# A change to a kernel

A Trainium2 kernel in raw Bass. Each change is traced through the code before it is run; then its result is given, and at the end why.

## The inputs

From the reference program:

~~~python
D_MODEL = 1024
BATCH = 1
SEQ = 256
DEPTH = 1
CHUNK = 64
N_META = 16
SB_BLOCK = 128
HEAD_DIM = 64
SB_HEADS = D_MODEL // 128
RW_HEADS = D_MODEL // 128
C_SB = SB_HEADS * HEAD_DIM
C_RW = RW_HEADS * HEAD_DIM
W_LORA = 64
A_LORA = 64
V_LORA = 32
G_LORA = 160
RW_COLS = 3 * C_RW + W_LORA + A_LORA + G_LORA
IN_COLS = 3 * C_SB + RW_COLS + 2 * D_MODEL
FFN_HIDDEN = ((8 * D_MODEL // 3 + 255) // 256) * 256
RMS_EPS = 1e-6
GN_EPS = 64e-5
GDN_HEADS = 4
GDN_DK = 128
GDN_DV = 128
HG_HEADS = 4
HG_DK = 128
HG_DV = 128
GDN_QK = GDN_HEADS * GDN_DK
GDN_V = GDN_HEADS * GDN_DV
HG_K = HG_HEADS * HG_DK
HG_V = HG_HEADS * HG_DV
D_MIX = GDN_V + HG_V
D_IN = 2 * GDN_QK + 2 * GDN_V + 2 * GDN_HEADS + 2 * HG_K + 2 * HG_V
CONV_K = 4
N_EXPERTS = 64
N_GROUPS = 8
TOPK_GROUPS = 4
TOP_K = 8
D_EXPERT = 256
D_SHARED = 256
ROUTE_SCALE = 2.5
MOE_BLOCK = 128
EPS = 1e-6
_drawn_inputs = setup_inputs
def setup_inputs(seed=0):
    out = dict(first_inputs(seed))
    for name, value in second_inputs(seed + 1).items():
        if name != "x":
            out[name + "_2"] = value
    return out
def setup_inputs(seed=0):
    import zlib
    import numpy as np
    out = dict(_drawn_inputs(seed))
    spreads = {}
    factors = {'ln_x_b': 2.996,
     'norm1_w_2': 4.291,
     'gdn_norm_w_2': 24.953,
     'hg_lb_2': 6.467,
     'hg_norm_w_2': 20.785,
     'final_norm_w_2': 8.74,
     'w_up': 2.712,
     'a0': 3.073,
     'norm2_w_2': 8.0,
     'router_bias_2': 6.68}
    for name, (base, spread) in spreads.items():
        noise = np.random.default_rng([zlib.crc32(name.encode()), seed]).standard_normal(out[name].shape)
        drawn = base * np.exp(spread * noise) if base else spread * noise
        out[name] = __import__('jax').numpy.asarray(drawn.astype(out[name].dtype))
    for name, factor in factors.items():
        out[name] = (out[name] * factor).astype(out[name].dtype)
    return out
~~~

## The kernel

This version passes the check below. Parts that the changes do not touch are left out, as marked.

~~~python
import numpy as np
import concourse.bass as bass
from concourse import mybir
from contextlib import ExitStack, nullcontext
F32 = mybir.dt.float32
F32R = mybir.dt.float32r
ALU = mybir.AluOpType
ACT = mybir.ActivationFunctionType
AX = mybir.AxisListType
P = 128
D = 1024
KD = D // P
# ... lines 13 to 15 left out
HEADS, DH = 8, 64
C = HEADS * DH
# ... lines 18 to 23 left out
T2 = SEQ
GH = 4
# ... lines 26 to 36 left out
    def __init__(self, nc, ctx, name, after=None):
        self.name = name
        self.sem = ctx.enter_context(nc.semaphore(name)) if after is None else after.sem
        self.first = self.value = 0 if after is None else after.value
    def count(self, n):
        return self.first + n
    def on(self, instruction, by=1):
        instruction.then_inc(self.sem, by)
        self.value += by
        return self.value
# ... lines 47 to 49 left out
    def take(self, *shape):
        n = int(np.prod(shape))
        view = self.view(self.at, *shape)
        self.at += n
        assert self.at <= self.end, (self.at, self.end)
        return view
# ... lines 56 to 77 left out
def build(nc, a, out):
    ctx = ExitStack()
    with ctx:
# ... lines 81 to 84 left out
        ring = ring_stack.enter_context(nc.sbuf_tensor("weight_ring", [P, RING, SLOT], F32))
# ... lines 86 to 92 left out
        bank = [ctx.enter_context(nc.psum_tensor(f"bank{i}", [P, 512], F32)) for i in range(8)]
# ... lines 94 to 96 left out
        ones = mem.take(P)
# ... lines 98 to 109 left out
        eps_rms, eps_gn, one_col = mem.take(1), mem.take(1), mem.take(1)
# ... lines 111 to 119 left out
        def param(name, i=0):
            if name in ROWS0:
                r = ROWS0[name][0] + i
                return vec0[:, r:r + 1]
            r = ROWS1[name][0] + i
            return vec1[:, r:r + 1]
        pe_s = Signal(nc, ctx, "tensor_done")
        act_s = Signal(nc, ctx, "scalar_done")
        dve_s = Signal(nc, ctx, "vector_done")
        pool_s = Signal(nc, ctx, "gpsimd_done")
# ... lines 130 to 133 left out
        V, S, G, T = nc.vector, nc.scalar, nc.gpsimd, nc.tensor
# ... lines 135 to 164 left out
        for n, (_, _, parts) in enumerate(plan):
# ... lines 166 to 218 left out
                def _(sp):
                    load_slots(sp, first_slot + n_slots + RING)
                    if "sp" in between:
                        between["sp"](sp)
# ... lines 223 to 265 left out
                    def _(pool):
                        between["pool"](pool)
# ... lines 268 to 342 left out
        def put_in(engine, m, psum):
            w = tiles[m][2]
            if m == 0:
                engine.wait_ge(s_x1rs.sem, 2)
            if m < 4:
                return V.scalar_tensor_tensor(out=qT[:, m, :], in0=psum, scalar=DH ** -0.5, in1=rstd1, op0=ALU.mult, op1=ALU.mult)
            dst = (kT[:, m - 4, 0:T1] if m < 8 else vT[:, m - 8, :] if m < 12
# ... lines 350 to 395 left out
        with nc.Block() as block:
# ... lines 397 to 450 left out
            def _(pool):
                def step(instruction):
                    pool.wait_ge(pool_s.sem, pool_s.on(instruction))
# ... lines 454 to 509 left out
            def _(pe):
                pe.wait_ge(pool_s.sem, 3)
# ... lines 512 to 532 left out
        with nc.Block() as block:
            @block.gpsimd
            def _(pool):
                pool_s.on(G.memset(v_tok[:, 2, :], 0.0))
            @block.tensor
            def _(pe):
                for i, n in enumerate(NT_TOK):
                    for j in range(CT):
                        t = T.transpose(bank[i][0:n, j * P:j * P + P], vT[:, j, i * P:i * P + n], ident)
                    pe_s.on(t)
            @block.vector
            def _(dve):
                dve.wait_ge(pool_s.sem, pool_s.value)
                for i, n in enumerate(NT_TOK):
                    dve.wait_ge(pe_s.sem, pe_s.value - 2 + i)
                    dve_s.on(V.tensor_copy(v_tok[0:n, i, :], bank[i][0:n, :]))
# ... lines 549 to 559 left out
        with nc.Block() as block:
            @block.tensor
            def _(pe):
# ... lines 563 to 570 left out
                def sums(h):
# ... lines 572 to 575 left out
                    for i in range(3):
                        c, q0, n = SEG[i]
                        m = T.matmul(bank[b][:, c:c + n], tri, sp_[h][:, c:c + n], start=True, stop=(i == 2))
                        for i2 in range(i + 1, 3):
                            c2, q2, n2 = SEG[i2]
                            o = c + q2 - q0
                            T.matmul(bank[b][:, o:o + n2], ones, sp_[h][:, c2:c2 + n2], start=False, stop=(i2 == 2))
# ... lines 583 to 599 left out
            def _(act):
                for h in range(HEADS):
                    act.wait_ge(s_abs.sem, h + 1)
                    s_exp.on(S.activation(sp_[h], sp_[h], ACT.Exp))
                for h in range(HEADS):
                    act.wait_ge(s_exp.sem, h + 1)
                    s_ln.on(S.activation(sp_[h], sp_[h], ACT.Ln, bias=one_col))
                for h in range(HEADS):
                    act.wait_ge(s_la.sem, h + 1)
                    s_att.on(S.activation(zm[h], zm[h], ACT.Exp))
# ... lines 610 to 636 left out
        MODC, ROUND = 512, 32
        s_ada = Signal(nc, ctx, "modulation_pieces_used")
        s_ada_row = Signal(nc, ctx, "modulation_rows_copied")
        s_ada_turn = Signal(nc, ctx, "modulation_rows_turned")
# ... lines 641 to 644 left out
        for n in range(3 * ROUND):
            i = (n % ROUND) % ADA_SLOTS[n // ROUND]
            ada_in_slot[i] += 16
            ada_arrived.append(ada_in_slot[i])
        def ada_load(sp, slots, n):
            i = (n % ROUND) % len(slots)
            if n % ROUND >= len(slots):
                sp.wait_ge(s_ada.sem, n - len(slots) + 1)
            cb, k = n // KD, n % KD
            ada_ready[i].on(sp.dma_start(slots[i], a["w_ada_2"][0][k * P:k * P + P, cb * MODC:cb * MODC + MODC]), 16)
        def ada_use(pe, slots, n, rows):
            i, c, k = (n % ROUND) % len(slots), (n // KD) % 4, n % KD
            pe.wait_ge(ada_ready[i].sem, ada_arrived[n])
            for j in range(4):
                mm = T.matmul(rows[32 * j:32 * j + 32, c * P:c * P + P], csil[:, k, :].broadcast_to([P, 32]),
                              slots[i][:, j * P:j * P + P], start=(k == 0), stop=(k == KD - 1), skip_group_check=True)
            s_ada.on(mm)
        def ada_copy(act, slots, r, rows):
            act.wait_ge(s_ada.sem, ROUND * (r + 1))
            s_ada_row.on(S.activation(slots[0], rows[:, :], ACT.Copy))
        def ada_turn(pe, slots, r, turned):
            pe.wait_ge(s_ada_row.sem, r + 1)
            for c in range(4):
                t = T.transpose(turned[:, c * P:c * P + P], slots[0][:, c * P:c * P + P], ident)
            s_ada_turn.on(t)
        def ada_add(dve, r, turned):
            dve.wait_ge(s_ada_turn.sem, r + 1)
            c0 = ROWS1["b_ada_2"][0] + 16 * r
            s_mod.on(V.tensor_tensor(mod[:, 16 * r:16 * r + 16].rearrange("p (c j) -> p c j", j=4),
                                     turned[:, :].rearrange("p (c j r) -> p c j r", c=4, j=4)[:, :, :, 0],
                                     vec1[:, c0:c0 + 16].rearrange("p (c j) -> p c j", j=4), ALU.add))
# ... lines 676 to 689 left out
        ada_w = [mr.take(MODC) for _ in range(3)]
# ... lines 691 to 694 left out
        with nc.Block() as block:
            @block.sync
            def _(sp):
                for n in range(ROUND):
                    ada_load(sp, ada_w, n)
            @block.gpsimd
            def _(pool):
                for ap in (vS[:, :, 0:CH], vS[:, :, CH + T1:CH + T1P], Q2[:, :, NCH - 1, :, :], K2[:, :, NCH - 1, :, :]):
                    pool.wait_ge(pool_s.sem, pool_s.on(G.memset(ap, 0.0)))
            @block.vector
            def _(dve):
                for first, count, dst in ((0, 4, lambda j: sh[:, j, :]), (4, 4, lambda j: sh[:, 4 + j, :]),
# ... lines 707 to 714 left out
                    for j in range(count):
                        dve_s.on(V.scalar_tensor_tensor(out=dst(j), in0=diff[:, j, :], scalar=param("mu_rw", first + j),
                                                        in1=raw[:, first + j, 1:1 + T1], op0=ALU.mult, op1=ALU.add))
            @block.scalar
            def _(act):
                act.wait_ge(dve_s.sem, dve_s.value)
                act_s.on(S.activation(sh[0:64, 8, :], sh[0:64, 8, :], ACT.Tanh))
                n = act_s.on(S.activation(g_in, g_in, ACT.Sigmoid))
            @block.tensor
            def _(pe):
                for n in range(9):
                    ada_use(pe, ada_w, n, bank[7])
# ... lines 727 to 733 left out
                for n in range(9, 14):
                    ada_use(pe, ada_w, n, bank[7])
            @block.scalar
            def _(act):
                for m in range(CT):
                    act.wait_ge(pe_s.sem, pe_s.value - 7 + m)
                    act_s.on(S.activation(ld[:, m, 0:T1], bank[m][:, 0:T1], ACT.Sigmoid, bias=param("w0", m)))
                for m in range(CT):
                    act.wait_ge(pe_s.sem, pe_s.value - 3 + m)
                    act_s.on(S.activation(rate[:, m, :], bank[(4, 5, 6, 0)[m]][:, 0:T1], ACT.Sigmoid, bias=param("a0", m)))
            @block.vector
            def _(dve):
                dve.wait_ge(dve_s.sem, dve_s.value)
                for j in range(CT):
                    n = dve_s.on(V.tensor_scalar(kk[:, j, :], sh[:, 4 + j, :], param("k_k", j), None, ALU.mult))
# ... lines 749 to 759 left out
            def _(pe):
# ... lines 761 to 764 left out
                for n in range(14, ROUND):
                    ada_use(pe, ada_w, n, bank[7])
                ada_turn(pe, ada_w, 0, bank[6])
            @block.scalar
            def _(act):
                act.wait_ge(dve_s.sem, dve_s.value)
                act_s.on(S.activation(e_pos, c_sum, ACT.Exp))
                act_s.on(S.activation(e_neg, c_sum, ACT.Exp, scale=-1.0))
                act_s.on(S.activation(ld, ld, ACT.Exp))
            @block.vector
            def _(dve):
                exps = act_s.value
                rates = exps - 3
                for j in range(CT):
                    dve.wait_ge(pe_s.sem, pe_s.value - 3 + j)
                    n = dve_s.on(V.tensor_scalar(grow[:, j, :], bank[j][:, 0:T1], 1e-24, None, ALU.max))
            @block.scalar
            def _(act):
                act.wait_ge(dve_s.sem, dve_s.value)
                act.wait_ge(act_s.sem, act_s.on(S.activation(grow, grow, ACT.Ln)))
                act_s.on(S.activation(grow, grow, ACT.Exp, scale=-0.5))
            @block.vector
            def _(dve):
# ... lines 788 to 799 left out
                for dst, i, x, e in ((Q2, 0, kk, ld), (Q2, 1, sh[:, 0:4, :], e_pos), (K2, 0, rate, e_neg), (K2, 1, work, e_neg)):
                    dve_s.on(V.tensor_tensor(dst[:, :, 0:NCH - 1, i, :], chunks(x, NCH - 1), chunks(e, NCH - 1), ALU.mult))
                    dve.wait_ge(pool_s.sem, pool_s.value)
# ... lines 803 to 805 left out
            def _(act):
                ada_copy(act, ada_w, 0, bank[7])
# ... lines 808 to 858 left out
            def _(act):
                for ch in range(NCH):
                    act.wait_ge(pe_s.sem, pe0 + 2 * NCH + ch + 1)
                    for par in range(2):
                        act_s.on(S.activation(K2tok[:, ch * CT:ch * CT + CT, 64 * par:64 * par + 64],
                                              bank[4 + (2 * ch + par) % 4][:, 0:CT * 64].rearrange("p (a b) -> p a b", b=64), ACT.Copy))
        four = lambda b: b[:, 0:CT * CH].rearrange("p (a b) -> p a b", b=CH)
        group = lambda g: slice(CT * g, CT * g + CT)
        with nc.Block() as block:
            dve0, pe0, act0 = dve_s.value, pe_s.value, act_s.value
            @block.gpsimd
            def _(pool):
                for n in range(6):
                    for half in HALF:
                        pool.wait_ge(pool_s.sem, pool_s.on(G.tensor_copy(low2[half, n, :], lower[n][half, half])))
# ... lines 874 to 882 left out
            def _(act):
                for g in range(NCH):
                    act.wait_ge(pe_s.sem, pe0 + g + 1)
                    act_s.on(S.activation(L[:, group(g), :], four(bank[g]), ACT.Copy))
            @block.vector
            def _(dve):
                dve.wait_ge(pool_s.sem, pool_s.value)
# ... lines 890 to 903 left out
            def _(act):
                for g in range(NCH):
                    act.wait_ge(pe_s.sem, pe0 + NCH + g + 1)
                    act_s.on(S.activation(Xs[:, group(g), :], four(bank[g]), ACT.Copy))
# ... lines 908 to 917 left out
        updates = [sum(2 if keep_t[k] else 1 for k in range(i + 1)) for i in range(len(todo))]
# ... lines 919 to 969 left out
            def _(act):
                for i in range(len(todo)):
                    act.wait_ge(s_w.sem, i + 1)
                    if i >= 2:
                        act.wait_ge(s_xw.sem, i - 1)
                    s_wc.on(S.activation(WWs[:, i % 2], four(bank[i % 2]), ACT.Copy))
# ... lines 976 to 1115 left out
        dev, sq, gnr = mg.take(CT, T1), mg.take(CT, T1), mg.take(CT, T1)
# ... lines 1117 to 1119 left out
            def _(pe):
                for j in range(CT):
                    pe_s.on(T.matmul(bank[j][:, 0:T1], blk64, y_rw[:, j, :], start=True, stop=True))
                for j in range(CT):
                    pe_s.on(T.matmul(bank[4 + j][:, 0:T1], blk64, rk[:, j, :], start=True, stop=True))
# ... lines 1125 to 1145 left out
            def _(act):
                for j in range(CT):
                    act.wait_ge(pe_s.sem, pe0 + 8 + j + 1)
                    act_s.on(S.activation(gnr[:, j, :], bank[j][:, 0:T1], ACT.Ln, bias=eps_gn, scale=1.0 / DH))
                act.wait_ge(act_s.sem, act_s.value)
                act_s.on(S.activation(gnr, gnr, ACT.Exp, scale=-0.5))
# ... lines 1152 to 1216 left out
        def merge(engine, m, psum):
# ... lines 1218 to 1220 left out
            if m < 3 * KD:
                engine.wait_ge(act_s.sem, gates0 + j + 1)
# ... lines 1223 to 1225 left out
            engine.wait_ge(act_s.sem, gates0 + KD + j + 1)
            engine.wait_ge(s_mix.sem, s_mix.on(V.tensor_tensor(merged[:, j, :], psum, gates[:, KD + j, :], ALU.mult)))
            engine.wait_ge(dve_s.sem, parts0 + j + 1)
# ... lines 1229 to 1270 left out
        LOW = KD * T2 + 12 * (3 + T2) + 5 * GH * T2
# ... lines 1272 to 1279 left out
        gate_a, f_b, i_b, q_b, gate_b = (proj_b[:, i] for i in range(5))
        o_all = view(LOW, KD, T2)
# ... lines 1282 to 1310 left out
        s_x2lo = Signal(nc, ctx, "second_x_lo_ready", after=s_ryc)
        s_bahi = Signal(nc, ctx, "beta_gate_weights_split", after=s_st)
        s_strsq = Signal(nc, ctx, "stream_out_squares", after=s_state)
        s_stracc = Signal(nc, ctx, "stream_out_squares_added", after=s_lm)
# ... lines 1315 to 1318 left out
        block = ffn_stack.enter_context(nc.Block())
        @block.sync
        def _(sp):
            load_slots(sp, W_IN2 + RING)
# ... lines 1323 to 1412 left out
        def _(pool):
# ... lines 1414 to 1421 left out
            for j in range(1, KD):
                pool.wait_ge(s_strsq.sem, s_strsq.count(j + 1))
                if j > 1:
                    pool.wait_ge(s_stracc.sem, s_stracc.count(j - 1))
# ... lines 1426 to 1451 left out
        def second_norm_act(act):
# ... lines 1453 to 1460 left out
            act.wait_ge(pool_s.sem, pool_marks["eps"])
# ... lines 1462 to 1465 left out
        def put_in2(engine, m, psum):
            dst = raw2[:, m, 3:3 + T2] if m < 12 else proj_b[:, (m - 12) // 4, m % 4, :]
# ... lines 1468 to 1473 left out
        gcB = m2.take(GH, T2)
# ... lines 1475 to 1480 left out
        ada_w2 = [m2.take(MODC) for _ in range(6)]
# ... lines 1482 to 1484 left out
        two = lambda b: b[:, :].rearrange("p (a b) -> p a b", b=T2)
# ... lines 1486 to 1505 left out
        def front_pe(pe, m):
# ... lines 1507 to 1522 left out
            if m == 16:
                pe.wait_ge(s_stracc.sem, s_stracc.count(KD - 1))
# ... lines 1525 to 1541 left out
        def front_act(act, m):
# ... lines 1543 to 1549 left out
            if 8 <= m < 12:
                for j in (2 * m - 16, 2 * m - 15):
                    if j == 0:
                        act.wait_ge(s_x2lo.sem, s_x2lo.count(KD))
# ... lines 1554 to 1576 left out
        def front_dve(dve, m):
            if 3 <= m <= 18 and m % 3 == 0:
                p = m // 3 - 1
                if p == 0:
                    dve.wait_ge(pool_s.sem, pool_marks["pad"])
# ... lines 1582 to 1663 left out
        WW2 = m2b.take(2, 4, P)
# ... lines 1665 to 1680 left out
            def _(sp):
                for n in range(ROUND, ROUND + 22):
                    ada_load(sp, ada_w2, n)
# ... lines 1684 to 1739 left out
                dve.wait_ge(dve_s.sem, marks["cut"])
# ... lines 1741 to 1743 left out
            def _(pe):
                pe.wait_ge(dve_s.sem, marks["n2"])
                for q in range(2):
                    for i in range(4):
                        t = T.transpose(bank[q][:, i * P:i * P + P], X2[:, 4 * q + i, :], ident)
                    pe_s.on(t)
# ... lines 1750 to 1761 left out
            def _(act):
                for q in range(2):
                    act.wait_ge(pe_s.sem, marks["turned"] + q)
                    act.wait_ge(dve_s.sem, marks["lower", q])
                    act_s.on(S.activation(L2[:, 4 * q:4 * q + 4, :], pair(bank[q]), ACT.Copy))
            @block.gpsimd
            def _(pool):
                pool_s.on(G.memset(Tm2[0:64, :, 0:64], 0.0))
                pool.wait_ge(dve_s.sem, marks["cut"])
                pool.wait_ge(pe_s.sem, marks["turned"] + 1)
                pool_s.on(G.memset(X2, 0.0))
# ... lines 1773 to 1879 left out
        s_gate_p = Signal(nc, ctx, "branch_inputs_turned", after=s_far2c)
# ... lines 1881 to 1884 left out
        with nc.Block() as block:
            @block.sync
            def _(sp):
                for n in range(ROUND + 22, ROUND + 30):
                    ada_load(sp, ada_w2, n)
            def pieces(pe, at):
                for n in range(ROUND + 16 + at, ROUND + 18 + at):
                    ada_use(pe, ada_w2, n, bank[7])
            def turn(pe, q):
# ... lines 1894 to 1896 left out
                s_gate_p.on(t)
            def turned(act, q):
                act.wait_ge(s_gate_p.sem, s_gate_p.count(q + 1))
# ... lines 1900 to 1909 left out
            def _(pe):
                turn(pe, 0)
            @block.tensor
            def _(pe):
                pe.wait_ge(dve_s.sem, marks["rhs"])
                for h in range(GH):
                    mm = T.matmul(bank[0][:, h * P:h * P + P], X2[:, 2 * h, :], RR[:, h, :], start=True, stop=True)
                pe_s.on(mm)
            @block.scalar
            def _(act):
                act.wait_ge(pe_s.sem, pe_s.value)
                act_s.on(S.activation(vn[:, 0:4, :], pair(bank[0]), ACT.Copy))
                s_gate_a.on(S.activation(kB, f_b, ACT.Sigmoid, scale=-1.0))
                act.wait_ge(s_gate_a.sem, s_gate_a.count(1))
                s_gate_a.on(S.activation(f_b, f_b, ACT.Sigmoid))
            @block.tensor
            def _(pe):
                pieces(pe, 0)
# ... lines 1928 to 1935 left out
            def _(act):
                act.wait_ge(pe_s.sem, pe_s.value - 1)
                act_s.on(S.activation(S2, pair(bank[1]), ACT.Copy))
                s_gate_a.on(S.activation(q_sig, mats(q_b), ACT.Sigmoid))
                turned(act, 0)
            @block.tensor
            def _(pe):
                pieces(pe, 2)
# ... lines 1944 to 1949 left out
            def _(dve):
                dve.wait_ge(s_gate_a.sem, s_gate_a.count(2))
                for h in range(GH):
                    s_gate_d.on(V.tensor_scalar(f_b[:, h, :], f_b[:, h, :], lb1[:, h:h + 1], lb[:, h:h + 1], ALU.mult, ALU.add))
            @block.vector
            def _(dve):
                dve.wait_ge(pe_s.sem, pe_s.value)
                vt = vtok.rearrange("p (h c) t -> p h c t", c=2)
                dve.wait_ge(dve_s.sem, dve_s.on(V.tensor_tensor(RR, vt[:, :, 1, :], pair(bank[3]), ALU.subtract)))
                for h in range(GH):
                    dve_s.on(V.tensor_scalar(RR[:, h, :], RR[:, h, :], cols[:, 3, h:h + 1], None, ALU.mult))
            @block.tensor
            def _(pe):
                pieces(pe, 4)
                pe.wait_ge(dve_s.sem, dve_s.value)
                for h in range(GH):
                    mm = T.matmul(bank[4][:, h * P:h * P + P], X2[:, 2 * h + 1, :], RR[:, h, :], start=True, stop=True)
                pe_s.on(mm)
            @block.scalar
            def _(act):
                act.wait_ge(pe_s.sem, pe_s.value)
                act_s.on(S.activation(vn[:, 4:8, :], pair(bank[4]), ACT.Copy))
                act.wait_ge(s_gate_d.sem, s_gate_d.count(GH))
                s_gate_a.on(S.activation(f_b, f_b, ACT.Ln))
                turned(act, 1)
            @block.tensor
            def _(pe):
                pieces(pe, 6)
# ... lines 1978 to 1983 left out
            def _(pe):
                pe.wait_ge(s_gate_a.sem, s_gate_a.count(4))
                turn(pe, 1)
            @block.vector
            def _(dve):
                for h in range(GH):
                    s_gate_d.on(V.tensor_scalar(kB[:, h, :], kB[:, h, :], lb1[:, h:h + 1], None, ALU.mult))
                dve.wait_ge(s_gate_a.sem, s_gate_a.count(3))
                s_gate_d.on(V.tensor_tensor(mats(q_b), mats(q_b), q_sig, ALU.mult))
            @block.vector
            def _(dve):
# ... lines 1995 to 1997 left out
                dve_s.on(V.tensor_copy(ov[:, :, 1, :], pair(bank[5])))
                dve.wait_ge(s_gate_a.sem, s_gate_a.count(5))
# ... lines 2000 to 2042 stand in the diff
        Kb = [mh.take(GH * T2) for _ in range(2)]
        acc = mh2.take(2 * GH, P)
        masked, summed = mh.take(2 * GH, B32), mh.take(2 * GH, B32)
        cross_e, cross_k, cross_q = mh2.take(2, GH, P), mh2.take(GH, P), mh2.take(GH, P)
        by_head = lambda ap: ap.rearrange("p (h t) -> p h t", h=GH)
        low2 = Memory(second_kept, 0, KD * T2 + 12 * (3 + T2))
        cross = low2.take(GH, P)
# ... lines 2050 to 2072 stand in the diff
        s_a = Signal(nc, ctx, "level_products")
        s_m = Signal(nc, ctx, "level_masked")
        s_acc = Signal(nc, ctx, "level_added")
        s_far = Signal(nc, ctx, "far_blocks_copied", after=s_xw)
        LEVELS = (6, 5, 4, 3, 2, 1, 0)
        NEAR = 2
        blocks = lambda ap, m, at, w: ap[:, m * P + at:m * P + at + w]
# ... lines 2080 to 2086 stand in the diff
                def halves(ap, n):
                    return ap.rearrange("p (k i t) -> p k i t", i=2, t=1 << n)
                def exponents(t):
# ... lines 2090 to 2096 left out
                def operands(t):
# ... lines 2098 to 2101 left out
                    s_qk.on(V.tensor_tensor(halves(Qb[t % 2], n)[:, :, 1, :], halves(flat(q_b), n)[:, :, 1, :], halves(E[t % 2], n)[:, :, 1, :],
                                            ALU.mult))
                    s_qk.on(V.tensor_tensor(halves(Kb[t % 2], n)[:, :, 0, :], halves(flat(kB), n)[:, :, 0, :], halves(E[t % 2], n)[:, :, 0, :],
                                            ALU.mult))
                def mask(t):
                    r = 0 if t is None else t - NEAR + 1
                    dve.wait_ge(s_a.sem, 1 if t is None else t + 3)
                    if r >= 2:
                        dve.wait_ge(s_acc.sem, r - 1)
                    near_bank = bank[3 if t is None else 2 + t % 2]
# ... lines 2112 to 2121 stand in the diff
                s_qk.on(V.tensor_tensor(cross_q, q_b[:, :, P:T2], cross_e[:, 1], ALU.mult))
                mask(None)
                for t in range(1, 7):
                    if t + 1 < 7:
                        exponents(t + 1)
# ... lines 2127 to 2132 stand in the diff
                for j in range(P // B32):
                    rows = slice(B32 * j, B32 * j + B32)
                    s_acc.on(V.tensor_tensor(acc[rows, :, rows], summed[rows], masked[rows], ALU.add))
                ada_add(dve, 2, bank[0])
# ... lines 2137 to 2139 left out
                                                op0=ALU.add, op1=ALU.mult))
            @block.scalar
            def _(act):
# ... lines 2143 to 2153 stand in the diff
                s_far.on(S.activation(cross, pair(bank[4]), ACT.Copy))
                decays(3)
                act.wait_ge(s_a.sem, 4)
                for h in (0, 64):
                    s_far.on(S.activation(acc[h:h + B32, :, h + B32:h + 64],
                                          bank[1][h:h + B32, 0:2 * GH * B32].rearrange("p (m c) -> p m c", c=B32), ACT.Copy))
                for t in range(4, 7):
                    decays(t)
                ada_copy(act, ada_w2, 2, bank[5])
# ... lines 2163 to 2168 stand in the diff
                        pool.wait_ge(s_acc.sem, r - 1)
                    s_acc.on(G.tensor_tensor(summed, summed, masked, ALU.add))
            @block.tensor
            def _(pe):
# ... lines 2173 to 2176 left out
                                          start=True, stop=True)
                    s_a.on(mm)
                def pieces(i):
# ... lines 2180 to 2187 stand in the diff
                pe.wait_ge(s_qk.sem, 4)
# ... lines 2189 to 2194 stand in the diff
                    for h in (0, 64):
                        mm = T.matmul(bank[1][h:h + B32, m * B32:m * B32 + B32], blocks(Kb[1], m, h, B32), blocks(Qb[1], m, h + B32, B32),
                                      start=True, stop=True)
                s_a.on(mm)
                pieces(2)
                for t in range(NEAR, 7):
# ... lines 2201 to 2203 left out
                    near_products(Kb[t % 2], Qb[t % 2], bank[2 + t % 2])
                    pieces(t + 1)
                pe.wait_ge(s_far.sem, s_far.count(4))
                pe.wait_ge(s_acc.sem, 8)
                for h in range(GH):
                    o = (h % 2) * T2
                    T.matmul(bank[6 + h // 2][:, o:o + P], itok[:, 2 * h, :], acc[:, 2 * h, :], start=True, stop=True)
                    T.matmul(bank[6 + h // 2][:, o + P:o + T2], itok[:, 2 * h, :], cross[:, h, :], start=True, stop=False)
                    mm = T.matmul(bank[6 + h // 2][:, o + P:o + T2], itok[:, 2 * h + 1, :], acc[:, 2 * h + 1, :], start=False, stop=True)
                s_a.on(mm)
                ada_turn(pe, ada_w2, 2, bank[0])
            @block.scalar
            def _(act):
                act.wait_ge(s_a.sem, 10)
                for q in range(2):
                    act_s.on(S.activation(oB[:, 2 * q:2 * q + 2, :], two(bank[6 + q]), ACT.Copy))
        late_gate, late_rs = o_all[:, GH:2 * GH, :], E[0][:, 0:T2]
# ... lines 2221 to 2224 left out
        def late_norm_act(act):
            act.wait_ge(pe_s.sem, marks["late sum"])
            s_lnhi.on(S.activation(late_rs, bank[7][:, 0:T2], ACT.Ln, bias=eps_rms, scale=1.0 / C))
            act.wait_ge(s_lnhi.sem, s_lnhi.count(2))
            s_lnhi.on(S.activation(late_rs, late_rs, ACT.Exp, scale=-0.5))
# ... lines 2230 to 2232 left out
        def late_norm_dve(dve):
# ... lines 2234 to 2241 left out
            for h in range(GH):
                s_lngate.on(V.scalar_tensor_tensor(out=late_gate[:, h, :], in0=late_gate[:, h, :], scalar=param("hg_norm_w_2", h), in1=late_rs,
# ... lines 2244 to 2247 left out
        def mixer_out(engine, m, psum):
# ... lines 2249 to 2252 left out
        take = lambda name, shape, dt: ctx.enter_context(nc.sbuf_tensor(name, shape, dt))
# ... lines 2254 to 2323 left out
        def load_piece(sp, k):
# ... lines 2325 to 2333 left out
            if k >= EXPERT_LOADS:
                kind, into = loads[k][0], raw_w[:, k % RAW, :]
                if kind == "stream":
                    sp.wait_ge(s_str_out.sem, s_str_out.count(64))
# ... lines 2338 to 2366 left out
        def router_tables(pool):
            pool_s.on(G.iota(count_row, [[1, P]], base=1, channel_multiplier=0, allow_small_or_imprecise_dtypes=True))
            pool_s.on(G.iota(token_id, [[1, T2]], base=0, channel_multiplier=0, allow_small_or_imprecise_dtypes=True))
            pool_s.on(G.iota(slot_id, [[1, 1]], base=1, channel_multiplier=1, allow_small_or_imprecise_dtypes=True))
            for half in HALF:
                pool.wait_ge(pool_s.sem, pool_s.value)
                pool_s.on(G.iota(slot_id64[half], [[1, 1]], base=1, channel_multiplier=1, allow_small_or_imprecise_dtypes=True))
            pool.wait_ge(pool_s.sem, pool_s.value)
            pool_s.on(G.memset(gb, 1.0))
            for j in range(1, KD - 1):
# ... lines 2377 to 2379 left out
                s_acc3.on(G.tensor_tensor(squares3[:, 0, :], squares3[:, 0, :], squares3[:, j, :], ALU.add))
        def stream_squares(act, m):
# ... lines 2382 to 2385 left out
            if m == KD - 1:
                act.wait_ge(s_sum3.sem, s_sum3.count(1))
                act.wait_ge(s_rs3.sem, s_rs3.count(1))
                s_rs3.on(S.activation(rs3, bank[0][:, 0:T2], ACT.Sqrt, bias=eps_rms, scale=1.0 / D))
        def stream_sum(pe, m):
            if m == KD - 1:
                pe.wait_ge(s_acc3.sem, s_acc3.count(KD - 2))
                T.matmul(bank[0][:, 0:T2], ones, squares3[:, 0, :], start=True, stop=False)
                pe.wait_ge(s_sq3.sem, s_sq3.count(KD))
                s_sum3.on(T.matmul(bank[0][:, 0:T2], ones, squares3[:, KD - 1, :], start=False, stop=True))
# ... lines 2396 to 2399 left out
        with nc.Block() as block:
            @block.vector
            def _(dve):
                marks["late squares"] = dve_s.on(V.tensor_tensor(wsq, oB, oB, ALU.mult))
            @block.scalar
            def _(act):
                s_lnhi.on(S.activation(out2_hi[:, 0:GH, :], o_all[:, 0:GH, :], ACT.Copy))
            @block.vector
            def _(dve):
                dve.wait_ge(s_lnhi.sem, s_lnhi.count(1))
                s_olo.on(V.tensor_tensor(out2_lo[:, 0:GH, :], o_all[:, 0:GH, :], out2_hi[:, 0:GH, :].bitcast(F32), ALU.subtract), GH)
            @block.tensor
            def _(pe):
                pe.wait_ge(dve_s.sem, marks["late squares"])
                for h in range(GH):
                    mm = T.matmul(bank[7][:, 0:T2], ones, wsq[:, h, :], start=(h == 0), stop=(h == GH - 1))
                marks["late sum"] = pe_s.on(mm)
# ... lines 2417 to 2471 left out
        s_got_lo = Signal(nc, ctx, "gathered_lo_ready")
        s_got_p = Signal(nc, ctx, "gathered_pair_ready")
# ... lines 2474 to 2482 stand in the diff
        tail_x = piece_at(EXPERT_LOADS % RAW).take(2, D)
        gate_row = piece_at((EXPERT_LOADS + 1) % RAW).take(D)
# ... lines 2485 to 2490 left out
        with nc.Block() as block:
            dve0 = dve_s.value
            @block.sync
            def _(sp):
                sp.wait_ge(s_ids.sem, 1)
                sp.wait_ge(s_xt.sem, 4)
                for k in range(4, len(loads)):
                    if k == 5:
                        sp.wait_ge(s_str_out.sem, s_str_out.count(64))
# ... lines 2500 to 2503 left out
            def _(pool):
                pool.wait_ge(pool_s.sem, pool_s.on(G.memset(lt8, 1.0)))
                pool_s.on(G.affine_select(out=lt8, in_=lt8, compare_op=ALU.is_gt, fill=0.0, base=0,
# ... lines 2507 to 2529 left out
            def _(pe):
                def product(e, t):
                    n = t if e == 0 else 4 + 6 * (e - 1) + t
                    pe.wait_ge(s_lo.sem, n + 1 if e == 0 else n)
                    if e == 0:
                        pe.wait_ge(s_xlo.sem, 4)
                        pe.wait_ge(s_str_c.sem, s_str_c.count(5))
                    elif e == 1 and t == 0:
                        pe.wait_ge(s_silu.sem, 1)
                    elif t == 0:
# ... lines 2540 to 2564 left out
                def gather(i, q):
# ... lines 2566 to 2572 left out
                    elif q == 1 and i >= 1:
# ... lines 2574 to 2671 left out
                for c in range(2):
                    if c == 1:
                        pe.wait_ge(s_str_c.sem, s_str_c.count(3))
# ... lines 2675 to 2723 left out
            def _(act):
# ... lines 2725 to 2744 left out
                def sigmoid(e):
# ... lines 2746 to 2748 left out
                    S.activation(esig, bank[4][:, :], ACT.Sigmoid).then_inc(s_esig.sem, 1)
# ... lines 2750 to 2767 left out
                for c in range(2):
                    S.activation(scores[:, c, :], bank[6 + c][:, 0:NE], ACT.Sigmoid).then_inc(s_scores.sem, 1)
# ... lines 2770 to 2778 left out
                act.wait_ge(s_str_t.sem, s_str_t.count(1))
                s_str_c.on(S.activation(gate_rows[0:KD, :], bank[7][0:KD, 3 * P:4 * P], ACT.Copy))
                for half in range(2):
                    act.wait_ge(s_str_t.sem, s_str_t.count(half + 2))
                    s_str_c.on(S.activation(stream_row[:, half * 512:half * 512 + 512], bank[4 + half][:, :], ACT.Copy))
                for half in range(2):
                    act.wait_ge(s_str_t.sem, s_str_t.count(half + 4))
                    s_str_c.on(S.activation(chosen_row[half].rearrange("p a t -> p (a t)"), bank[4 + half][:, :], ACT.Copy))
                act.wait_ge(s_str_c.sem, s_str_c.count(5))
# ... lines 2788 to 2799 left out
                for i in range(STEPS):
# ... lines 2801 to 2812 left out
                    S.activation(act_m, bank[6][:, 0:FE].rearrange("p (f t) -> p f t", f=2), ACT.Sigmoid).then_inc(s_one_sig.sem, 1)
# ... lines 2814 to 2820 left out
                    S.activation(act_p, bank[4][:, 0:FE].rearrange("p (f t) -> p f t", f=2), ACT.Sigmoid).then_inc(s_pair_sig.sem, 1)
# ... lines 2822 to 2845 left out
            def _(dve):
# ... lines 2847 to 2877 left out
                def spreads(i):
                    if i == 0:
                        dve.wait_ge(s_str_out.sem, s_str_out.count(64))
# ... lines 2881 to 2923 left out
                dve.wait_ge(pool_s.sem, pool_s.value)
# ... lines 2925 to 3058 left out
            def _(sp):
                for c in range(2):
                    sp.wait_ge(s_last.sem, tail_at["out"][c])
                    stored.on(sp.dma_start(out[0, c * P:c * P + P, :], tail_x[:, c, :]), 16)
                sp.wait_ge(stored.sem, stored.value)
# ... lines 3064 to 3082 left out
~~~

## The check

Each version is built for the chip and then run in the instruction-level simulator with its race detector on. The run must end, and the outputs must be finite and agree with the reference within bounds. A version can fail by a data race, a semaphore race, a deadlock, NaN or inf, wrong values, a read of memory that it has not written, or a refusal by the build. The simulator fills memory that was never written with NaN and refuses most reads of bytes that still belong to an earlier tile. The race detector takes semaphore waits and drains, with what follows from them, as order. Queue order serves between TensorE's matmuls and transposes, except in the row-tile case below; on another engine it does not order a compute instruction's write after an earlier compute instruction's read, whatever the distance. It also counts as data races, when nothing orders them, two engines on one PSUM bank and 32-partition quadrant, reads included; two matmuls from different row tiles of one tiling mode into one bank and quadrant; and two Pool instructions in which different Q7 cores both read or both write the same 16 partitions, the cores being counted from each operand's start partition. A wait on an engine's compute instruction covers its earlier compute instructions. Most reads of SBUF or PSUM bytes last written under another tensor's name are refused, padding included.

## Change 1, to the kernel above

~~~diff
--- before.py
+++ after.py
@@ -2000,43 +2000,6 @@
                 for h in range(GH):
                     s_gate_d.on(V.tensor_tensor_scan(bcum[:, h, :], reset128, f_b[:, h, :], 0.0, ALU.mult, ALU.add))
         oAh = oA.rearrange("p (h c) t -> p h (c t)", c=2)
-        def gated_norm(o, sq, norm, gate, gain, dst, per_head, beside={}):
-            with nc.Block() as block:
-                @block.vector
-                def _(dve):
-                    dve_s.on(V.tensor_tensor(sq, o, o, ALU.mult))
-                @block.tensor
-                def _(pe):
-                    pe.wait_ge(dve_s.sem, dve_s.value)
-                    for h in range(GH):
-                        if per_head:
-                            mm = T.matmul(bank[h // 2][:, (h % 2) * T2:(h % 2) * T2 + T2], ones, sq[:, h, :], start=True, stop=True)
-                        else:
-                            mm = T.matmul(bank[0][:, 0:T2], ones, sq[:, h, :], start=(h == 0), stop=(h == GH - 1))
-                    pe_s.on(mm)
-                @block.scalar
-                def _(act):
-                    act_s.on(S.activation(dst, gate, ACT.Sigmoid))
-                    act.wait_ge(pe_s.sem, pe_s.value)
-                    if per_head:
-                        for q in range(2):
-                            act_s.on(S.activation(norm[:, 2 * q:2 * q + 2, :], two(bank[q]), ACT.Ln, bias=eps_rms, scale=1.0 / P))
-                    else:
-                        act_s.on(S.activation(norm[:, 0, :], bank[0][:, 0:T2], ACT.Ln, bias=eps_rms, scale=1.0 / C))
-                    n = GH if per_head else 1
-                    act.wait_ge(act_s.sem, act_s.value)
-                    act_s.on(S.activation(norm[:, 0:n, :], norm[:, 0:n, :], ACT.Exp, scale=-0.5))
-                @block.vector
-                def _(dve):
-                    dve.wait_ge(act_s.sem, act_s.value)
-                    for h in range(GH):
-                        dve_s.on(V.scalar_tensor_tensor(out=sq[:, h, :], in0=o[:, h, :], scalar=gain(h), in1=norm[:, h if per_head else 0, :],
-                                                        op0=ALU.mult, op1=ALU.mult))
-                    dve.wait_ge(dve_s.sem, dve_s.on(V.tensor_tensor(dst, dst, gate, ALU.mult)))
-                    dve_s.on(V.tensor_tensor(dst, dst, sq, ALU.mult))
-                for engine in ("sync", "tensor", "scalar", "vector", "gpsimd"):
-                    if engine in beside:
-                        {"sync": block.sync, "tensor": block.tensor, "scalar": block.scalar, "vector": block.vector, "gpsimd": block.gpsimd}[engine](beside[engine])
         mh, mh2 = Memory(m2b.tensor, 0, AT_LATE), Memory(m2.tensor, 0, MIX2)
         E = [mh2.take(GH * T2) for _ in range(2)]
         Qb = [mh.take(GH * T2) for _ in range(2)]
@@ -2050,23 +2013,13 @@
         oB = low2.take(GH, T2)
         wsq = low2.take(GH, T2)
         flat = lambda ap: ap.rearrange("p h t -> p (h t)")
-        def clear_operands(pool):
-            for ap in Qb + Kb + [acc]:
-                pool.wait_ge(pool_s.sem, pool_s.on(G.memset(ap, 0.0)))
-        def rest_of_round(sp):
-            for n in range(ROUND + 30, 2 * ROUND):
-                ada_load(sp, ada_w2, n)
-            sp.wait_ge(s_ada_turn.sem, 2)
-            for n in range(2 * ROUND, 2 * ROUND + 6):
-                ada_load(sp, ada_w2, n)
-        def end_of_round(pe):
-            for n in range(ROUND + 24, 2 * ROUND):
-                ada_use(pe, ada_w2, n, bank[7])
-            ada_turn(pe, ada_w2, 1, bank[6])
-        gated_norm(oAh, WW2.rearrange("p a b c -> p (a b c)").rearrange("p (h t) -> p h t", h=GH), gcB, gate_a,
-                   lambda h: param("gdn_norm_w_2"), o_all[:, 0:GH, :], True,
-                   beside={"sync": rest_of_round, "tensor": end_of_round, "scalar": lambda act: ada_copy(act, ada_w2, 1, bank[7]),
-                           "vector": lambda dve: ada_add(dve, 1, bank[6]), "gpsimd": clear_operands})
+        ada_row1 = [mh.take(MODC)]
+        oA_sq = WW2.rearrange("p a b c -> p (a b c)").rearrange("p (h t) -> p h t", h=GH)
+        first_out = o_all[:, 0:GH, :]
+        s_ng_act = Signal(nc, ctx, "first_branch_norm_functions", after=s_strsq)
+        s_ng_dve = Signal(nc, ctx, "first_branch_norm_steps", after=s_stracc)
+        s_ng_pe = Signal(nc, ctx, "first_branch_square_sums", after=s_x2lo)
+        s_clear = Signal(nc, ctx, "level_operands_cleared", after=s_gate_p)
         s_e = Signal(nc, ctx, "level_exponents")
         s_ee = Signal(nc, ctx, "level_decays")
         s_qk = Signal(nc, ctx, "level_operands")
@@ -2080,7 +2033,7 @@
         with nc.Block() as block:
             @block.sync
             def _(sp):
-                for n in range(2 * ROUND + 6, 3 * ROUND):
+                for n in range(ROUND + 30, 3 * ROUND):
                     ada_load(sp, ada_w2, n)
             @block.vector
             def _(dve):
@@ -2112,10 +2065,19 @@
                     s_m.on(V.tensor_tensor(summed if t is None else masked,
                                            near_bank[:, 0:2 * GH * B32].rearrange("p (m c) -> p m c", c=B32),
                                            near[:, 0 if t is None else LEVELS[t] + 1, :].unsqueeze(1).broadcast_to([P, 2 * GH, B32]), ALU.mult))
+                def first_norm():
+                    dve.wait_ge(s_ng_act.sem, s_ng_act.count(4))
+                    for h in range(GH):
+                        s_ng_dve.on(V.scalar_tensor_tensor(out=oA_sq[:, h, :], in0=oAh[:, h, :], scalar=param("gdn_norm_w_2"), in1=wsq[:, h, :],
+                                                           op0=ALU.mult, op1=ALU.mult))
+                    dve.wait_ge(s_ng_dve.sem, s_ng_dve.count(2 + GH))
+                    s_ng_dve.on(V.tensor_tensor(first_out, first_out, oA_sq, ALU.mult))
+                s_ng_dve.on(V.tensor_tensor(oA_sq, oAh, oAh, ALU.mult))
                 exponents(0)
                 last = bcum[:, :, P - 1:P].broadcast_to([P, GH, P])
                 s_e.on(V.tensor_tensor(cross_e[:, 0], last, bcum[:, :, 0:P], ALU.subtract))
                 exponents(1)
+                dve.wait_ge(s_clear.sem, s_clear.count(5))
                 operands(0)
                 dve.wait_ge(s_ee.sem, 3)
                 s_qk.on(V.tensor_tensor(cross_k, kB[:, :, 0:P], cross_e[:, 0], ALU.mult))
@@ -2127,6 +2089,12 @@
                     operands(t)
                     if t > NEAR:
                         mask(t - 1)
+                    if t == 1:
+                        dve.wait_ge(s_ng_act.sem, s_ng_act.count(1))
+                        s_ng_dve.on(V.tensor_tensor(first_out, first_out, gate_a, ALU.mult))
+                        ada_add(dve, 1, bank[6])
+                    if t == 2:
+                        first_norm()
                 mask(6)
                 dve.wait_ge(s_acc.sem, 4)
                 dve.wait_ge(s_m.sem, 6)
@@ -2143,11 +2111,18 @@
                 def decays(t):
                     act.wait_ge(s_e.sem, 2 * t + 3 if t else 2)
                     s_ee.on(S.activation(E[t % 2], E[t % 2], ACT.Exp))
+                s_ng_act.on(S.activation(first_out, gate_a, ACT.Sigmoid))
                 decays(0)
                 s_ee.on(S.activation(cross_e[:, 1], bcum[:, :, P:T2], ACT.Exp))
                 act.wait_ge(s_e.sem, 3)
                 s_ee.on(S.activation(cross_e[:, 0], cross_e[:, 0], ACT.Exp))
                 decays(1)
+                act.wait_ge(s_ng_pe.sem, s_ng_pe.count(1))
+                for q in range(2):
+                    s_ng_act.on(S.activation(wsq[:, 2 * q:2 * q + 2, :], two(bank[q]), ACT.Ln, bias=eps_rms, scale=1.0 / P))
+                act.wait_ge(s_ng_act.sem, s_ng_act.count(3))
+                s_ng_act.on(S.activation(wsq, wsq, ACT.Exp, scale=-0.5))
+                ada_copy(act, ada_row1, 1, bank[7])
                 decays(2)
                 act.wait_ge(s_a.sem, 3)
                 s_far.on(S.activation(acc[0:64, :, 64:P], bank[0][0:64, :].rearrange("p (m c) -> p m c", c=64), ACT.Copy))
@@ -2163,6 +2138,8 @@
                 act_s.on(S.activation(o_all[:, GH:2 * GH, :], gate_b, ACT.Sigmoid))
             @block.gpsimd
             def _(pool):
+                for ap in Qb + Kb + [acc]:
+                    s_clear.on(G.memset(ap, 0.0))
                 for r in range(1, 5):
                     pool.wait_ge(s_m.sem, r + 1)
                     if r >= 2:
@@ -2180,8 +2157,14 @@
                     for n in range(2 * ROUND + 4 * i, 2 * ROUND + 4 * i + 4):
                         ada_use(pe, ada_w2, n, bank[5])
                 near_products(flat(kB), flat(q_b), bank[3])
-                pieces(0)
+                pe.wait_ge(s_ng_dve.sem, s_ng_dve.count(1))
+                for h in range(GH):
+                    mm = T.matmul(bank[h // 2][:, (h % 2) * T2:(h % 2) * T2 + T2], ones, oA_sq[:, h, :], start=True, stop=True)
+                s_ng_pe.on(mm)
+                for n in range(ROUND + 24, 2 * ROUND):
+                    ada_use(pe, ada_w2, n, bank[7])
                 pe.wait_ge(s_qk.sem, 2)
+                pe.wait_ge(s_ng_act.sem, s_ng_act.count(3))
                 for m in range(2 * GH):
                     mm = T.matmul(bank[0][0:64, m * 64:m * 64 + 64], blocks(Kb[0], m, 0, 64), blocks(Qb[0], m, 64, 64), start=True, stop=True)
                 s_a.on(mm)
@@ -2189,6 +2172,8 @@
                 for h in range(GH):
                     mm = T.matmul(bank[4][:, h * P:h * P + P], cross_k[:, h, :], cross_q[:, h, :], start=True, stop=True)
                 s_a.on(mm)
+                ada_turn(pe, ada_row1, 1, bank[6])
+                pieces(0)
                 pieces(1)
                 pe.wait_ge(s_qk.sem, 6)
                 for m in range(2 * GH):
@@ -2474,9 +2459,9 @@
         s_put = Signal(nc, ctx, "put_steps")
         s_yhi = Signal(nc, ctx, "out_hi_ready")
         s_ylo = Signal(nc, ctx, "out_lo_ready")
-        s_str_t = Signal(nc, ctx, "stream_turned", after=s_x2lo)
-        s_str_c = Signal(nc, ctx, "stream_copied", after=s_strsq)
-        s_str_out = Signal(nc, ctx, "stream_stored", after=s_stracc)
+        s_str_t = Signal(nc, ctx, "stream_turned", after=s_ng_pe)
+        s_str_c = Signal(nc, ctx, "stream_copied", after=s_ng_act)
+        s_str_out = Signal(nc, ctx, "stream_stored", after=s_ng_dve)
         s_left = Signal(nc, ctx, "sums_left_half", after=s_lngate)
         s_last = Signal(nc, ctx, "last_steps", after=s_lnhi)
         s_last_sq = Signal(nc, ctx, "last_squares", after=s_olo)
~~~

### Trace

1. The diff, hunk by hunk.
- `gated_norm` is removed. It was a separate block using banks 0/1, `gcB` and `WW2`.
- `clear_operands`, `rest_of_round` and `end_of_round` are removed. With them goes `sp.wait_ge(s_ada_turn.sem, 2)`. New names: `ada_row1` (512 floats in `mh`), `oA_sq`, `first_out`, and the signals `s_ng_act`, `s_ng_dve`, `s_ng_pe`, `s_clear`.
- The sync loop now runs n = 62..95 in one go.
- Vector: `first_norm` is added, with a squares op, a wait on `s_clear` count 5, and extra work at t = 1 and t = 2.
- Scalar: a Sigmoid, two Ln, an Exp into `wsq`, and `ada_copy` into `ada_row1`.
- Pool: five memsets at the head.
- Tensor: norm sums into banks 0/1, `ada_use` for 56..63, an extra wait, and `ada_turn` and `pieces(0)` later.
- The three stream signals continue after the new ones.

2. Norm chain. Vector does `s_ng_dve.on(V.tensor_tensor(oA_sq, oAh, oAh, ALU.mult))`, reaching count 1. Tensor waits for count 1, and its four matmuls fill bank 0 (h = 0, 1) and bank 1 (h = 2, 3). Each output is 256 floats, so two fit the 2 KiB bank. Scalar's Sigmoid gives `s_ng_act` 1, it waits for `s_ng_pe` 1, its Ln calls give 2 and 3, and after the wait for 3 the Exp gives 4. Every operand is legal for its engine. `wsq` is written by Ln before any read.

3. Is bank 0 rewritten under the Ln? Tensor has `pe.wait_ge(s_ng_act.sem, s_ng_act.count(3))` before the 64-wide products into bank 0, and bank 1 comes later in the same queue. That closes both banks.

4. Vector's tail of the norm. At t = 1 it waits for the Sigmoid (count 1) and multiplies by `gate_a`, giving `s_ng_dve` 2. `first_norm` waits for Exp (4), and its four ops give 3..6. The wait for `count(2 + GH)` = 6 covers both the t = 1 multiply and the four writes of `oA_sq`. The last op reads settled data.

5. Clears. Five memsets (two Qb, two Kb, acc) give `s_clear` 5, and vector waits for 5 before `operands(0)`. Scalar writes into `acc` only after `s_a` 3, which needs `s_qk`, so the memset is ordered transitively. The five targets are separate, so no two Pool cores share a target tile.

6. Could a cycle arise? Tensor order: near products, sums after `s_ng_dve` 1, `ada_use` 56..63, `s_qk` 2, products, `s_qk` 4, cross products, `ada_turn`. The turn needs `s_ada_row` 2 from scalar's `ada_copy`, which waits for `s_ada` 64, already given by use 63. Vector's `ada_add(dve, 1, ...)` at t = 1 needs that turn, but `s_qk` 4 was given before. Scalar's `decays(2)` needs `s_e` 7, from `exponents(2)` at the start of t = 1, before vector stops there. No cycle appears.

7. Banks 7, 6 and 5. Pieces of round 1 go to bank 7, copied after `s_ada` 64. The turn uses bank 6 and is read by vector after `s_ada_turn` 2. The final output reaches bank 6 only after `s_acc` 8, which vector gives later than `ada_add`. Bank 5 starts with `pieces(0)`. These hold.

8. Space and aliases. `ada_row1` adds 2 KiB to `mh`, whose end `AT_LATE` is left out, as are the places of `oA` and `WW2`. The old clears ran beside the norm, so Qb, Kb and acc are clear of both. For E, masked and `ada_row1` the printed lines do not decide.

9. Sync loop by hand. `ada_w2` has 6 slots and ROUND = 32. `ada_load` uses slot `(n % ROUND) % 6` and waits only under `if n % ROUND >= len(slots)`.
- n = 62: 30 % 6 = slot 0, waits for `s_ada` 57.
- n = 63: 31 % 6 = slot 1, waits for 58, so uses up to 57 are complete.
- n = 64: 0 % 6 = slot 0, and 0 >= 6 is false, so no wait.
- n = 65: slot 1, no wait. n = 66: slot 2, no wait. Likewise up to 69 in slot 5.
- n = 70: waits for 65.
- n = 95: 31 % 6 = slot 1, waits for 90.

10. What orders load 64 after the earlier traffic of slot 0? That slot's last load is 62, read by use 62. When sync issues 64, `s_ada` is only guaranteed to be 58. The old code stood at `sp.wait_ge(s_ada_turn.sem, 2)`, which follows `ada_copy`, itself after all 64 uses. The new loop has nothing there, and there is no block boundary between 63 and 64.

11. The fault is concrete. DMA 62 writes `slots[0]`, and DMA 64 is issued two instructions later with no wait on 62's completion. The Trainium skill's "DMA: Bandwidth & Descriptors" says DMAs on one queue are not ordered in their writes, and only the full completion count orders them. Both write the same 512 columns on 128 partitions. Matmul 62 then reads slot 0 while DMA 64 may be landing. Slot 2 has it too: load 66 overwrites what use 58 reads, though only uses through 57 are known done. Slots 3, 4 and 5 face uses 59, 60 and 61 the same way.

12. The semaphore side follows. Loads 62 and 64 both raise `ada_ready[0]`, so tensor's wait for `ada_arrived[62]` could be met by a mix of the two. That is a semaphore race as well. It shows at tensor's wait for 62, whereas the overlapping write exists as soon as 64 is issued, while 62's transfer has just begun.

13. Weighing. The norm chain, the bank reuse and the order of waits hold as printed; hidden placements stay open. The missing guard at the round boundary is present on every schedule. The overlapping accesses to the ada slots should be met first, with the shared semaphore second and wrong modulation values behind them. The forecast is a data race on `ada_w2` at loads 64..69.

Verdict before the run: it fails with a data race (chance of passing: 4 in 100).

### Result

The version failed with a data race.

~~~text
RaceCondition: Single-core race (core 0)
WRITE(mixer2_memory_7514) without proper synchronization with prior op WRITE(mixer2_memory_7514) that updates modulation_slot0 to 272, but this WRITE only waited on modulation_slot0 >= 256. Both are SDMA packets (numbered per (queue, engine) ring, over the whole run, in the order their producers registered them): prior is packets on HWDGE queue of SP (qSPDynamicHW) engines 0,1,2,3,4,5,6,7,8,9,10,11,12,13,14,15 (#143 on engine 0); current is packets on HWDGE queue of SP (qSPDynamicHW) engines 0,1,2,3,4,5,6,7,8,9,10,11,12,13,14,15 (#145 on engine 0): same ring (engine 0), but no packet from #143 [cut]
Prior Instruction I-10037 :  SP DMACopy wait:S[modulation_pieces_used]>=57 out=[dt.float32@mixer2_memory_7514_set+5909:[[10576, 128], [1, 512]]] in=[dt.float32@in_w_ada_2_set+4722176:[[6144, 128], [1, 512]]] queue=qSPDynamicHW mode=Copy oob_is_err=True cce_op=AluOpType.bypass single_packet=False ant_dge_precooked=True  update:S[modulation_slot0]+=16
Current Instruction I-10040 :  SP DMACopy out=[dt.float32@mixer2_memory_7514_set+5909:[[10576, 128], [1, 512]]] in=[dt.float32@in_w_ada_2_set+4096:[[6144, 128], [1, 512]]] queue=qSPDynamicHW mode=Copy oob_is_err=True cce_op=AluOpType.bypass single_packet=False ant_dge_precooked=True  update:S[modulation_slot0]+=16
~~~

## Trying a fix

Steps 10 and 11 found it: I-10037 is load 62, waiting for 57 and raising `modulation_slot0` to 272; I-10040 is load 64, with no wait printed. The 256 is load 56's arrival. Load 64 needs `s_ada` at 64. The ring text is cut.

~~~diff
--- before.py
+++ after.py
@@ -2035,4 +2035,6 @@
             def _(sp):
                 for n in range(ROUND + 30, 3 * ROUND):
+                    if n == 2 * ROUND:
+                        sp.wait_ge(s_ada.sem, 2 * ROUND)
                     ada_load(sp, ada_w2, n)
             @block.vector
~~~

Count 64 follows use 63, so all round 1 loads have landed and all six slots have been read before load 64. Loads 62 and 63 precede the wait, and use 64 follows it, so no cycle arises. The row copy now has `ada_row1`, so the old turn wait is unnecessary. The main risk is a hidden overlap among `ada_row1`, E, `wsq` and left-out tiles. Chance of passing: 80 in 100.

The patched version passed the check.

The run confirms the guard and shows no failure from the tiles whose placement is left out; the patched version was not run on a chip. The patch cures the fault. "Load 64 needs `s_ada` at 64" is false: slot 0 is last read by use 62, so 63 is enough; load 65 needs 64. The patch gives up the overlap of load 64 with use 63. No other printed loop crosses a round without a block's end.

## Why change 1 failed

The Trainium skill's page "DMA: Bandwidth & Descriptors" decides: one queue or engine does not order two DMAs' writes, and only the full completion count does. Before change 1, `sp.wait_ge(s_ada_turn.sem, 2)` protected these loads, since that turn follows `ada_copy`, which waits until `s_ada` is 64. On a chip, load 64 could also overwrite weights that matmul 62 has yet to read (not run).

The trace in hindsight. The forecast of a data race was right, and the deciding steps 9, 10 and 11 hold. Step 8 left the placements of E, `masked` and `ada_row1` open for want of lines; the patched version changes only the sync loop and passed, so the simulator run shows no failure from them. Step 5 is wrong that no two Pool cores share a target tile: the cores divide each tile's partitions among them. The memsets need no wait between them because their targets are separate and each covers all partitions from the first, so a core meets the same 16 partitions in every one. Step 12 named a second fault, the increments of `ada_ready[0]` by loads 62 and 64. The patched version does not have it, since load 64 waits until use 62 is done, and that use follows load 62's arrival.

To carry over. When load loops over a ring of slots are merged and a wait between them disappears, run the slot index across the round boundary, and check that each load the modulo guard skips still waits for the last use of its slot.
